# A change to a kernel

A Trainium2 kernel in raw Bass. Each change is traced through the code before it is run; then its result is given, and at the end why.

## The inputs

From the reference program:

~~~python
D_MODEL = 1024
BATCH = 1
SEQ = 512
DEPTH = 1
DEC_BATCH = 8
DEC_SEQ = 4
PAST_LEN = 4096
PAGE_SIZE = 128
D_MIX = D_MODEL
D_MLSTM = D_MIX // 2
MH = 4
DH = D_MLSTM // MH
D_S5 = D_MIX // 4
S5_CH = 16
S5_G = D_S5 // S5_CH
S5_P = 64
D_CONV = D_MIX - D_MLSTM - D_S5
CONV_W = 3
D_FF = ((8 * D_MODEL // 3 + 127) // 128) * 128
CHUNK = 64
EPS = 1e-6
SPLIT_SIZES = (D_MLSTM, D_MLSTM, D_MLSTM, D_MLSTM, MH, MH, D_S5, D_CONV, D_CONV, D_CONV)
PROJ_W = sum(SPLIT_SIZES)
kernel_name = "hymba_style_mlstm_s5_shortconv_macaron"
_drawn_inputs = setup_inputs
def setup_inputs(seed: int = 0) -> dict:
    key = jax.random.key(seed)
    ks = jax.random.split(key, 32)
    f32 = jnp.float32
    nrm = lambda k, shp, s: jax.random.normal(k, shp, f32) * s
    L = DEPTH
    a_im = jnp.broadcast_to(jnp.pi * jnp.arange(S5_P, dtype=f32), (L, S5_G, S5_P))
    fg_base = jnp.broadcast_to(jnp.linspace(3.0, 6.0, MH, dtype=f32), (L, MH))
    return {
        "x_prompt": nrm(ks[0], (BATCH, SEQ, D_MODEL), 1.0),
        "x_sample": nrm(ks[1], (DEC_BATCH, DEC_SEQ, D_MODEL), 1.0),
        "state_mlstm_C": nrm(ks[2], (L, DEC_BATCH, MH, DH, DH), 0.1),
        "state_mlstm_n": nrm(ks[3], (L, DEC_BATCH, MH, DH), 0.1),
        "state_mlstm_m": nrm(ks[4], (L, DEC_BATCH, MH), 0.5),
        "state_s5_re": nrm(ks[5], (L, DEC_BATCH, S5_G, S5_P), 0.5),
        "state_s5_im": nrm(ks[6], (L, DEC_BATCH, S5_G, S5_P), 0.5),
        "state_conv": nrm(ks[7], (L, DEC_BATCH, CONV_W - 1, D_CONV), 1.0),
        "ffn1_w1": nrm(ks[8], (L, D_MODEL, D_FF), D_MODEL ** -0.5),
        "ffn1_w3": nrm(ks[9], (L, D_MODEL, D_FF), D_MODEL ** -0.5),
        "ffn1_w2": nrm(ks[10], (L, D_FF, D_MODEL), D_FF ** -0.5),
        "ffn2_w1": nrm(ks[11], (L, D_MODEL, D_FF), D_MODEL ** -0.5),
        "ffn2_w3": nrm(ks[12], (L, D_MODEL, D_FF), D_MODEL ** -0.5),
        "ffn2_w2": nrm(ks[13], (L, D_FF, D_MODEL), D_FF ** -0.5),
        "norm_g": 1.0 + nrm(ks[14], (L, 6, D_MODEL), 0.02),
        "w_in": nrm(ks[15], (L, D_MODEL, PROJ_W), D_MODEL ** -0.5),
        "ig_bias": nrm(ks[16], (L, MH), 0.1),
        "fg_bias": fg_base + nrm(ks[17], (L, MH), 0.1),
        "s5_a_re": -0.5 + nrm(ks[18], (L, S5_G, S5_P), 0.01),
        "s5_a_im": a_im + nrm(ks[19], (L, S5_G, S5_P), 0.01),
        "s5_log_dt": jax.random.uniform(ks[20], (L, S5_G), f32, math.log(0.001), math.log(0.1)),
        "s5_b_re": nrm(ks[21], (L, S5_G, S5_P, S5_CH), (2 * S5_CH) ** -0.5),
        "s5_b_im": nrm(ks[22], (L, S5_G, S5_P, S5_CH), (2 * S5_CH) ** -0.5),
        "s5_c_re": nrm(ks[23], (L, S5_G, S5_CH, S5_P), (2 * S5_P) ** -0.5),
        "s5_c_im": nrm(ks[24], (L, S5_G, S5_CH, S5_P), (2 * S5_P) ** -0.5),
        "s5_d": nrm(ks[25], (L, D_S5), 1.0),
        "w_glu": nrm(ks[26], (L, D_S5, D_S5), D_S5 ** -0.5),
        "conv_w": nrm(ks[27], (L, CONV_W, D_CONV), CONV_W ** -0.5),
        "mix_g": 1.0 + nrm(ks[28], (L, D_MIX), 0.02),
        "w_out": nrm(ks[29], (L, D_MIX, D_MODEL), D_MIX ** -0.5),
    }
def setup_inputs(seed=0):
    import zlib
    import numpy as np
    out = dict(_drawn_inputs(seed))
    spreads = {}
    factors = {}
    for name, (base, spread) in spreads.items():
        noise = np.random.default_rng([zlib.crc32(name.encode()), seed]).standard_normal(out[name].shape)
        drawn = base * np.exp(spread * noise) if base else spread * noise
        out[name] = __import__('jax').numpy.asarray(drawn.astype(out[name].dtype))
    for name, factor in factors.items():
        out[name] = (out[name] * factor).astype(out[name].dtype)
    return out
~~~

## The kernel

This version passes the check below. Parts that the changes do not touch are left out, as marked.

~~~python
from contextlib import ExitStack
import numpy as np
import concourse.bass as bass
from concourse import mybir
F32 = mybir.dt.float32
F32R = mybir.dt.float32r
I32 = mybir.dt.int32
ALU = mybir.AluOpType
ACT = mybir.ActivationFunctionType
P = 128
D_MODEL, SEQ, DEC_BATCH, DEC_SEQ = 1024, 512, 8, 4
MH, DH, S5_G, S5_P, S5_CH, D_CONV, CONV_W = 4, 128, 16, 64, 16, 256, 3
D_FF = 2816
EPS = 1e-6
TS = DEC_BATCH * DEC_SEQ
T = SEQ + TS
HALF = T // 2
KD = D_MODEL // P
FT = D_FF // P
PARTS = (8, 8, 6)
assert sum(PARTS) == FT
UNIT = KD * P
NT = SEQ // P
NTT = NT + 1
# ... lines 25 to 27 left out
WBLK = [sum(SEQ - P * i for i in range(j)) for j in range(NT + 1)]
WCOL = WBLK[NT] + P
BIG = 3.0e38
MAGIC = 12582912.0
M_GATE, M_U, M_Q, M_K, M_V, M_CG, M_HC, M_BG, M_O, M_END = 0, 1, 3, 7, 11, 15, 17, 19, 21, 25
FFN_UNITS = 2 * FT + KD * len(PARTS)
MIX_BASE = FFN_UNITS
OUT_BASE = MIX_BASE + M_END
FFN2_BASE = OUT_BASE + KD
PRM = {}
# ... lines 38 to 41 left out
    PRM[_n] = (_at, _at + _w)
    _at += _w
NPRM = _at
# ... lines 45 to 49 left out
NCST = _at
NCST2 = MH * P + CH
PI_BELOW = 3.1415925
INV_2PI = 0.15915494309189535
C1, C2, C3 = 6.28125, 0.0019350051879882812, 3.0199159819e-07
LN2_HI, LN2_LO, LOG2E = 0.693359375, -2.12194440e-4, 1.4426950408889634
def build(nc, A):
    with ExitStack() as ctx:
        place = [(nc.sbuf_base + 31) // 32 * 32]
        def sb(name, shape, dt=F32, at=None):
            n = int(np.prod(shape[1:])) * 4
            if at is None:
                at = place[0]
                place[0] += (n + 31) // 32 * 32
            return nc.alloc_sbuf_tensor_at(name, shape, dt, offset=at)
        def sem(name):
            return ctx.enter_context(nc.semaphore(name))
        ps = ctx.enter_context(nc.psum_tensor("ps", [P, 8, 512], F32))
        psf = ps[:].rearrange("p b c -> p (b c)")
        x = sb("x", [P, KD, T])
        xh = sb("xh", [P, KD, T], F32R)
        xl = sb("xl", [P, KD, T], F32R)
# ... lines 72 to 74 left out
        act_t = sb("act_t", [P, 2, T])
# ... lines 76 to 81 left out
        prm = sb("prm", [P, NPRM])
        cst = sb("cst", [P, NCST])
        gpost = sb("gpost", [P, 3, KD])
        stat = sb("stat", [P, 64])
# ... lines 86 to 114 left out
        mbc_at = arena_at + 4 * used[0]
# ... lines 116 to 120 left out
        cols = mix("cols", 60)
# ... lines 122 to 128 left out
        ang = sb("ang", [P, 5, CH], at=arena_at + 4 * hid_end)
        angd = sb("angd", [P, SJ, CH], at=arena_at + 4 * (hid_end + 5 * CH))
# ... lines 131 to 136 stand in the diff
        sn = sb("sn", [P, 2, MH, P], at=y_at + 4 * 2048)
        vw = sb("vw", [P, 2, NT, P + 1], at=y_at + 4 * 3072)
# ... lines 139 to 146 left out
        prm_ = {n: prm[:, a:b] for n, (a, b) in PRM.items()}
        cst_ = {n: cst[:, a:b] for n, (a, b) in CST.items()}
        ident, ones = cst_["ident"], cst_["ones"]
        norm_g = prm_["norm_g"].rearrange("p (n k) -> p n k", n=6)
# ... lines 151 to 153 left out
        h0 = prm_["h0"].rearrange("p (r j b) -> p r j b", r=2, j=SJ)
        conv0 = prm_["conv0"].rearrange("p (c b w) -> p c b w", c=2, w=2)
# ... lines 156 to 161 stand in the diff
        def pair(b):
            return ps[:, b:b + 2, 0:HALF]
# ... lines 164 to 169 left out
        split_done = sem("split_done")
        unit_used = sem("unit_used")
# ... lines 172 to 177 stand in the diff
        h_lo = sem("h_lo")
# ... lines 179 to 181 left out
        xsq_ready = sem("xsq_ready")
        xsq_used = sem("xsq_used")
        x_new = sem("x_new")
        stat_done = sem("stat_done")
        var_ready = sem("var_ready")
# ... lines 187 to 192 stand in the diff
        out_dma = sem("out_dma")
        m_out = sem("m_out")
        dve_chain = sem("dve_chain")
        pool_chain = sem("pool_chain")
        s5_par = sem("s5_par")
# ... lines 198 to 242 left out
        block = ctx.enter_context(nc.Block())
# ... lines 244 to 277 stand in the diff
                if i == 22:
                    spe.wait_ge(hst_ready, SJ)
                    spe.wait_ge(prod_ready, SJ)
                    spe.dma_start(cs[:], A["cT"]).then_inc(cs_in, 16)
                    spe.wait_ge(s5_out, 1)
                    store(A["o_ps5"], s5o[:])
                    store(A["o_ss5"], s5so[:])
                if i == 24:
# ... lines 286 to 293 stand in the diff
            spe.wait_ge(st_evac, MH)
# ... lines 295 to 301 stand in the diff
                store(A["o_yT"][:, kk], x[:, kk])
            spe.wait_ge(m_out, 16)
# ... lines 304 to 318 stand in the diff
                if last:
                    act.wait_ge(y_evac, yb + m + 3)
                    act.wait_ge(ysq_used, qb + m + 1)
                    nc.scalar.activation(act_t[:, s], y[:, m, :], ACT.Square).then_inc(ysq_ready, 1)
            def angles(n):
                for _ in range(n):
                    j = cnt["e"]
                    cnt["e"] += 1
                    act.wait_ge(ang_ready, j + 1)
                    nc.scalar.activation(ei[:, j], angd[:, j], ACT.Sin, scale=2 * PI_BELOW).then_inc(e_sin, 1)
                    nc.scalar.activation(er[:, j], angd[:, j], ACT.Sin, scale=PI_BELOW).then_inc(e_sin, 1)
                    act.wait_ge(e_sin, 3 * j + 2)
                    nc.scalar.activation(er[:, j], er[:, j], ACT.Square).then_inc(e_sin, 1)
            def ffn(f, u0, hb, yb, qb, before):
                prev = before
                for p, n in enumerate(PARTS):
                    last = p == len(PARTS) - 1
# ... lines 336 to 338 left out
                    split(u0, u0 % 2, half(0))
                    prev[0]()
# ... lines 341 to 360 stand in the diff
                            down_evac(2 * i - 2 + c, c, yb, qb, last)
                    prev = [lambda yb=yb, last=last: down_evac(6, 0, yb, qb, last),
                            lambda yb=yb, last=last: down_evac(7, 1, yb, qb, last)]
                    u0 = u1 + KD
# ... lines 365 to 370 stand in the diff
                act.wait_ge(var_ready, n + 1)
                nc.scalar.activation(stat[:, 8:8 + w], stat[:, 0:w], ACT.Sqrt).then_inc(std_ready, 1)
            def square(src, wait):
                n = cnt["sq"]
                cnt["sq"] += 1
                wait()
                if n >= 2:
                    act.wait_ge(xsq_used, n - 1)
                nc.scalar.activation(act_t[:, n % 2], src, ACT.Square).then_inc(xsq_ready, 1)
            def hi_part(kk):
                e = cnt["xs"]
                cnt["xs"] += 1
                act.wait_ge(xf_ready, e + 1)
                nc.scalar.copy(xh[:, kk], dve_t[:, e % 2]).then_inc(xh_ready, 1)
            def pre_norm(n_x):
                for kk in range(KD):
                    if n_x is None:
                        square(x[:, kk], lambda: act.wait_ge(x_in[kk // 2], 16))
                    else:
                        square(x[:, kk], lambda: act.wait_ge(x_new, n_x + kk + 1))
# ... lines 391 to 399 stand in the diff
            mix_split(0)
            tail[0]()
# ... lines 402 to 527 left out
                out_sq(m - 2)
# ... lines 529 to 535 stand in the diff
            root()
        @block.vector
        def _(dve):
            V = nc.vector
            chain = [0]
            def link(ins):
                chain[0] += 1
                ins.then_inc(dve_chain, 1)
                dve.wait_ge(dve_chain, chain[0])
            def note(ins):
                chain[0] += 1
# ... lines 547 to 560 stand in the diff
            def down_evac(m, s, yb, qb, u, p, last, banks):
                dve.wait_ge(unit_used, u + 3)
                if p == 0:
                    V.tensor_copy(halves(y[:, m, :]), pair(banks)).then_inc(y_evac, 1)
                else:
                    dve.wait_ge(y_evac, yb + m - KD + 3)
                    V.tensor_tensor(halves(y[:, m, :]), pair(banks), halves(y[:, m, :]), ALU.add).then_inc(y_evac, 1)
                if last:
# ... lines 569 to 575 stand in the diff
                    lo_part(u0, u0 % 2)
                    prev[0]()
# ... lines 578 to 595 stand in the diff
                            m = 2 * i - 2 + c
                            down_evac(m, c, yb, qb, u1 + m, p, last, 2 * c)
                    prev = [lambda yb=yb, p=p, last=last, u1=u1: down_evac(6, 0, yb, qb, u1 + 6, p, last, 0),
                            lambda yb=yb, p=p, last=last, u1=u1: down_evac(7, 1, yb, qb, u1 + 7, p, last, 2)]
                    u0 = u1 + KD
# ... lines 601 to 603 left out
            def scale_col(bank, width):
                n = cnt["norm"]
                cnt["norm"] += 1
                dve.wait_ge(stat_done, n + 1)
                V.tensor_scalar(stat[:, 0:NTT], ps[:, bank, 0:NTT], 1.0 / width, EPS, ALU.mult, ALU.add).then_inc(var_ready, 1)
                dve.wait_ge(std_ready, n + 1)
                V.reciprocal(stat[:, 16:16 + NTT], stat[:, 8:8 + NTT]).then_inc(rcol_ready, 1)
                dve.wait_ge(bc_done, n + 1)
# ... lines 612 to 614 left out
            def scaled(tiles):
                last = None
                for kk, write in tiles:
# ... lines 618 to 625 left out
                    last = (kk, e)
                lo_of(*last)
            def pre_norm(g):
                scale_col(3, D_MODEL)
                bc = psf[:, 6 * 512:6 * 512 + T]
                def write(kk):
# ... lines 632 to 639 stand in the diff
                        note(V.tensor_tensor(y[:, kk], y[:, kk], bc, ALU.mult))
                        done = chain[0]
                    if kk:
                        dve.wait_ge(dve_chain, before)
                        V.scalar_tensor_tensor(x[:, kk - 1], y[:, kk - 1], gpost[:, g, kk - 1:kk], x[:, kk - 1],
                                               ALU.mult, ALU.add).then_inc(x_new, 1)
                    before = done
            V.memset(stat[:, 56:57], 0.0).then_inc(split_done, 2)
            V.memset(stat[:, 57:58], 0.0).then_inc(unit_used, 2)
            V.memset(stat[:, 58:59], 0.0).then_inc(h_ready, 2)
            V.memset(stat[:, 59:60], 0.0).then_inc(y_evac, 2)
# ... lines 651 to 657 stand in the diff
                link(V.tensor_scalar(par(S0), src, LOG2E, MAGIC, ALU.mult, ALU.add))
                link(V.tensor_scalar(par(S0), par(S0), -MAGIC, None, ALU.add))
                link(V.tensor_scalar(par(S0), par(S0), -126.0, 127.0, ALU.max, ALU.min))
                link(V.scalar_tensor_tensor(par(S1), par(S0), -LN2_HI, src, ALU.mult, ALU.add))
                link(V.scalar_tensor_tensor(par(S1), par(S0), -LN2_LO, par(S1), ALU.mult, ALU.add))
                link(V.tensor_scalar(par(S2), par(S1), 1.0 / 5040, None, ALU.mult))
                for c in (720, 120, 24, 6, 2, 1):
                    link(V.scalar_tensor_tensor(par(S2), par(S2), 1.0 / c, par(S1), ALU.add, ALU.mult))
                link(V.tensor_scalar(par(S3).bitcast(I32), par(S0), 127.0, 8388608.0, ALU.add, ALU.mult))
                link(V.scalar_tensor_tensor(out, par(S2), 1.0, par(S3), ALU.add, ALU.mult))
            def reduce(out, src, parts):
# ... lines 669 to 705 stand in the diff
                    gate.n += 1
                    ins.then_inc(gv, 1)
# ... lines 708 to 922 left out
            def out_evac(m):
# ... lines 924 to 927 left out
                V.tensor_tensor(acc[:], acc[:], act_t[:, m % 2], ALU.add).then_inc(ysq_used, 1)
            for m in range(2, KD):
                u = OUT_BASE + m
                lo_part(u, u % 2)
# ... lines 932 to 944 stand in the diff
            chain = [0]
            def link(ins):
                chain[0] += 1
                ins.then_inc(pool_chain, 1)
                pool.wait_ge(pool_chain, chain[0])
            def note(ins):
                chain[0] += 1
                ins.then_inc(pool_chain, 1)
            def settle():
                pool.wait_ge(pool_chain, chain[0])
            def signal(s_):
                settle()
                G.memset(stat[:, 61:62], 0.0).then_inc(s_, 1)
            def par(r):
# ... lines 959 to 965 stand in the diff
                turns, whole, rest, small = (ang[:, n] for n in range(4))
# ... lines 967 to 1094 left out
                                     sbc[:, h, DEC_SEQ - 1::DEC_SEQ].unsqueeze(2).to_broadcast([P, DEC_BATCH, P]), ALU.mult))
                signal(cdec_ready)
# ... lines 1097 to 1104 stand in the diff
                    for i, (w, a) in enumerate(((wh, a_hi), (wh, a_lo), (wl, a_hi))):
                        for s in range(2):
# ... lines 1107 to 1125 stand in the diff
                            pe.wait_ge(split_done, u0 + 2 * i + c + 3)
                            pe.wait_ge(y_evac, yb + 2 * i + c + 1)
                            unit((u0 + c) % 2, 2 * c, n, hh, hl,
                                 (lambda kk: pe.wait_ge(h_lo, hb + kk + 1)) if c == 0 else None)
                    u0 += KD
                    hb += n
                    yb += KD
            def token_sums(src, bank, first, last):
                for c in range(NTT):
                    lo = P * c if c < NT else LAST
# ... lines 1136 to 1167 stand in the diff
            def gate_spread():
                pe.wait_ge(gv, 13)
                pe.wait_ge(ga, 8)
                pe.wait_ge(bus_evac, 4)
                for h in range(MH):
                    ins = mm(ps[:, 4 + h, :], sel[0:MH, h * P:(h + 1) * P], row(R_M, 0, SEQ), start=True, stop=True)
# ... lines 1174 to 1258 left out
            for h in range(MH):
# ... lines 1260 to 1270 stand in the diff
            for h in range(MH + 1):
                if h < MH:
# ... lines 1273 to 1280 left out
                    for b in range(DEC_BATCH):
                        c = slice(b * DEC_SEQ, (b + 1) * DEC_SEQ)
                        ins = mm(ps[:, 5, c], cs[:, h, b], qs[:, c], start=(b == 0), stop=False, skip_group_check=True)
                    ins.then_inc(inter_done, 1)
                    pe.wait_ge(st_evac, h)
                    pe.wait_ge(vw_ready, h + 1)
                    mm(ps[:, 7, :], sn[0:TS, 0, h], vbig[0:TS, 0:4].rearrange("p b d -> p (b d)"), start=True, stop=True)\
# ... lines 1288 to 1294 stand in the diff
                        .then_inc(cps_done, 1)
                    pe.wait_ge(p_ready, h + 1)
                    pe.wait_ge(xf_ready, 2 * KD + 4 + max(h - 1, 0))
                    for jb in range(NT):
                        mm(ps[:, 3 + h % 2, P * jb:], vn[:, h, jb], wgt[:, h, WBLK[jb]:WBLK[jb + 1]], start=(jb == 0),
                           stop=(jb == NT - 1), skip_group_check=True)
                    own = wgt[0:TS, h, WBLK[NT]:]
                    mm(ps[:, 5, 0:TS], sn[0:TS, 1, h], own[:, P - TS:], start=False, stop=True, skip_group_check=True)
                    for a in range(NT):
                        for jb in range(a + 1):
                            at = WBLK[jb] + P * (a - jb)
                            mm(ps[:, 5, TS + a:TS + a + 1], wgt[:, h, at:at + P], ones, start=False, stop=(jb == a),
                               skip_group_check=True)
                    mm(ps[:, 5, TS + NT:TS + NTT], own, ones[0:TS], start=False, stop=False, skip_group_check=True)
# ... lines 1309 to 1315 stand in the diff
                        mm(ps[:, 7, 0:P + 1], kn[:, h, a], vw[:, h % 2, a], start=(a == 0), stop=(a == NT - 1))
                    mm(ps[:, 7, P + 8:P + 8 + DEC_BATCH], sn[0:TS, 0, h], wkm[0:TS, h], start=True, stop=True)\
                        .then_inc(st_done, 1)
            for m in range(KD):
                u = OUT_BASE + m
                pe.wait_ge(split_done, u + 3)
                if m == 0:
                    pe.wait_ge(xf_ready, 3 * KD)
# ... lines 1324 to 1330 stand in the diff
    return w.reshape(rows, P, cols, P).transpose(2, 1, 0, 3).reshape(cols, P, rows * P)
# ... lines 1332 to 1359 left out
    xs = np.concatenate([np.asarray(i["x_prompt"])[0], np.asarray(i["x_sample"]).reshape(TS, D_MODEL)])
    out["xT"] = _features(xs)
    for f in range(2):
        w1, w3, w2 = (g(f"ffn{f + 1}_{w}") for w in ("w1", "w3", "w2"))
# ... lines 1364 to 1367 left out
    at = np.cumsum([0, dm, dm, dm, dm, MH, MH, 256, 256, 256, 256])
# ... lines 1369 to 1372 left out
    out["win"] = _tiles(np.concatenate([gate, u_, q_, k_, v_, c_, h_, b_, o_], axis=1), KD, M_END)
    order = lambda a: np.concatenate([a[768:1024], a[512:768], a[0:512]])
    out["wout"] = _tiles(order(g("w_out")), KD, KD)
    prm = np.zeros((P, NPRM), np.float32)
# ... lines 1377 to 1408 left out
    A = {n: nc.dram_tensor(n, a.shape, F32, kind="ExternalInput").ap() for n, a in arrays.items()}
    for n, shape in _OUTS.items():
        A[n] = nc.dram_tensor(n, shape, F32, kind="ExternalOutput").ap()
# ... lines 1412 to 1426 left out
~~~

## The check

Each version is built for the chip and then run in the instruction-level simulator with its race detector on. The run must end, and the outputs must be finite and agree with the reference within bounds. A version can fail by a data race, a semaphore race, a deadlock, NaN or inf, wrong values, a read of memory that it has not written, or a refusal by the build. The simulator fills memory that was never written with NaN and refuses most reads of bytes that still belong to an earlier tile.

## Change 1, to the kernel above

~~~diff
--- before.py
+++ after.py
@@ -131,6 +131,7 @@
         cst2 = sb("cst2", [P, NCST2], at=cg_at)
         sel, tpos = cst2[:, 0:MH * P], cst2[:, MH * P:]
         acc = sb("acc", [P, T], at=mbc_at)
+        bcs = sb("bcs", [P, T], at=mbc_at + 4 * T)
         pst = sb("pst", [P, MH, P + 1], at=hs_at)
         rows = sb("rows", [P, 8, T], at=y_at)
         kn = sb("kn", [P, MH, NT, P], at=y_at)
@@ -156,6 +157,7 @@
         n0 = prm_["n0"].rearrange("p (h b) -> p h b", h=MH)
         m0 = prm_["m0"][0:MH, :]
         R_G, R_F, R_E, R_B, R_GM, R_M, R_KEEP, R_BND = range(8)
+        R_IN = 24
         LRE, DT, THETA, MAG, FF, FHI, FLO, IDEN, AR, AI, FRE, FIM, S0, S1, S2, S3, S4, S5 = range(18)
         def halves(t):
             return t.rearrange("p (a c) -> p a c", a=2)
@@ -172,6 +174,8 @@
         xf_ready = sem("xf_ready")
         xh_ready = sem("xh_ready")
         xl_ready = sem("xl_ready")
+        a_ready = sem("a_ready")
+        bc_evac = sem("bc_evac")
         silu_ready = sem("silu_ready")
         h_ready = sem("h_ready")
         h_hi = sem("h_hi")
@@ -187,6 +191,8 @@
         std_ready = sem("std_ready")
         rcol_ready = sem("rcol_ready")
         bc_done = sem("bc_done")
+        gain_in = sem("gain_in")
+        cst_in = sem("cst_in")
         prm_in = sem("prm_in")
         x_in = [sem(f"x_in{i}") for i in range(4)]
         cs_in = sem("cs_in")
@@ -244,34 +250,41 @@
         OUTS_N = [0]
         @block.sync
         def _(spe):
-            spe.dma_start(prm[:], A["prm"]).then_inc(prm_in, 16)
-            for i in range(4):
-                spe.dma_start(x[:, 2 * i:2 * i + 2], A["xT"][:, 2 * i:2 * i + 2]).then_inc(x_in[i], 16)
-            spe.dma_start(cst[:], A["cst"]).then_inc(prm_in, 16)
-            spe.dma_start(cst2[:], A["cst2"]).then_inc(prm_in, 16)
-            def load(u, par, src, half_u, cols=UNIT):
+            def load(u, par, src, cols=UNIT):
                 spe.wait_ge(split_done, u + 1)
                 spe.dma_start(raw[par][:, 0:cols], src).then_inc(raw_full[par], 16)
             def ffn(f, u0):
                 w13, w2 = A[f"w13_{f}"], A[f"w2_{f}"]
                 k0 = 0
                 for n in PARTS:
-                    with spe.Fori(0, n) as i:
+                    first = 1 if f == 0 and k0 == 0 else 0
+                    with spe.Fori(first, n) as i:
                         for c in range(2):
-                            load(u0 + 2 * i + c, (u0 + c) % 2, w13[2 * k0 + 2 * i + c], None)
+                            load(u0 + 2 * i + c, (u0 + c) % 2, w13[2 * k0 + 2 * i + c])
                     u0 += 2 * n
                     with spe.Fori(0, KD // 2) as i:
                         for c in range(2):
-                            load(u0 + 2 * i + c, (u0 + c) % 2, w2[2 * i + c, :, k0 * P:(k0 + n) * P], None, n * P)
+                            load(u0 + 2 * i + c, (u0 + c) % 2, w2[2 * i + c, :, k0 * P:(k0 + n) * P], n * P)
                     u0 += KD
                     k0 += n
             def store(dst, src):
                 spe.dma_start(dst, src).then_inc(out_dma, 16)
                 OUTS_N[0] += 1
+            gains = slice(0, PRM["norm_g"][1])
+            spe.dma_start(prm[:, gains], A["prm"][:, gains]).then_inc(gain_in, 16)
+            spe.dma_start(x[:, 0:2], A["xT"][:, 0:2]).then_inc(x_in[0], 16)
+            load(0, 0, A["w13_0"][0])
+            for i in range(1, 4):
+                spe.dma_start(x[:, 2 * i:2 * i + 2], A["xT"][:, 2 * i:2 * i + 2]).then_inc(x_in[i], 16)
+                if i == 1:
+                    spe.dma_start(cst[:], A["cst"]).then_inc(cst_in, 16)
+            load(1, 1, A["w13_0"][1])
+            spe.dma_start(prm[:, gains.stop:], A["prm"][:, gains.stop:]).then_inc(prm_in, 16)
+            spe.dma_start(cst2[:], A["cst2"]).then_inc(prm_in, 16)
             ffn(0, 0)
             for i in range(M_END):
                 u = MIX_BASE + i
-                load(u, u % 2, A["win"][i], None)
+                load(u, u % 2, A["win"][i])
                 if i == 9:
                     spe.wait_ge(gv, 13)
                     spe.dma_start(A["o_m"], row(R_E, SEQ - 1, T)).then_inc(m_out, 16)
@@ -286,8 +299,8 @@
                     spe.wait_ge(outc_ready, 2)
                     store(A["o_pconv"], zp[:, :, SEQ:SEQ + 2])
                     store(A["o_sconv"], zs[:, :, :, DEC_SEQ:DEC_SEQ + 2])
-            load(OUT_BASE, OUT_BASE % 2, A["wout"][0], None)
-            load(OUT_BASE + 1, (OUT_BASE + 1) % 2, A["wout"][1], None)
+            load(OUT_BASE, OUT_BASE % 2, A["wout"][0])
+            load(OUT_BASE + 1, (OUT_BASE + 1) % 2, A["wout"][1])
             for h in range(MH):
                 spe.wait_ge(cps_used, 2 * h + 2)
                 store(A["o_sC"][:, h], cs[:, h])
@@ -295,7 +308,7 @@
             store(A["o_pC"], pst[:])
             store(A["o_sn"], nst[:])
             for m in range(2, KD):
-                load(OUT_BASE + m, (OUT_BASE + m) % 2, A["wout"][m], None)
+                load(OUT_BASE + m, (OUT_BASE + m) % 2, A["wout"][m])
             ffn(1, FFN2_BASE)
             for kk in range(KD):
                 spe.wait_ge(x_new, 2 * KD + kk + 1)
@@ -304,15 +317,15 @@
             spe.wait_ge(out_dma, 16 * OUTS_N[0])
         @block.scalar
         def _(act):
-            cnt = {"norm": 0, "xs": 0, "ysq": 0, "e": 0, "sq": 0}
+            cnt = {"norm": 0, "xs": 0, "bc": 0, "e": 0, "sq": 0}
             def split(u, par, half, cols=UNIT):
                 act.wait_ge(raw_full[par], 16 * (half + 1))
                 act.wait_ge(unit_used, u + 1)
                 nc.scalar.copy(wh[par][:, 0:cols], raw[par][:, 0:cols]).then_inc(hi_done, 1)
-            def up_evac(hm, m, s, u_w3, mi):
-                act.wait_ge(unit_used, u_w3 + 3)
-                act.wait_ge(h_ready, hm + 1)
-                nc.scalar.activation(halves(act_t[:, s]), pair(4 * s), ACT.Silu).then_inc(silu_ready, 1)
+            def silu(hm, s):
+                act.wait_ge(a_ready, hm + 1)
+                nc.scalar.activation(act_t[:, s], act_t[:, s], ACT.Silu).then_inc(silu_ready, 1)
+            def hidden_hi(hm, s, mi):
                 act.wait_ge(h_ready, hm + 3)
                 nc.scalar.copy(hh[:, mi, :], dve_t[:, s]).then_inc(h_hi, 1)
             def down_evac(m, s, yb, qb, last):
@@ -341,20 +354,28 @@
                     split(u0 + 1, (u0 + 1) % 2, half(1))
                     prev[1]()
                     split(u0 + 2, u0 % 2, half(2))
+                    if p == 0:
+                        scales_out()
+                    silu(hb, 0)
                     split(u0 + 3, (u0 + 1) % 2, half(3))
-                    up_evac(hb, 0, 0, u0 + 1, 0)
+                    hidden_hi(hb, 0, 0)
                     with act.Fori(1, n // 2) as i:
                         for c in range(4):
                             split(u0 + 4 * i + c, (u0 + c) % 2, (u0 + c) // 2 + 2 * i)
+                            mi, s = 2 * i - 1 + c // 2, (c // 2 + 1) % 2
                             if c % 2:
-                                mi = 2 * i - 1 + c // 2
-                                up_evac(hb + mi, None, (c // 2 + 1) % 2, u0 + 2 * mi + 1, mi)
+                                hidden_hi(hb + mi, s, mi)
+                            else:
+                                silu(hb + mi, s)
                     u1 = u0 + 2 * n
-                    if f == 0:
-                        angles((2, 1, 1)[p])
+                    if f == 0 and p:
+                        angles(2)
                     split(u1, u1 % 2, u1 // 2, n * P)
+                    silu(hb + n - 1, 1)
                     split(u1 + 1, (u1 + 1) % 2, (u1 + 1) // 2, n * P)
-                    up_evac(hb + n - 1, None, 1, u1 - 1, n - 1)
+                    hidden_hi(hb + n - 1, 1, n - 1)
+                    if last:
+                        sqrt_table()
                     with act.Fori(1, KD // 2) as i:
                         for c in range(2):
                             split(u1 + 2 * i + c, (u1 + c) % 2, (u1 + c) // 2 + i, n * P)
@@ -365,6 +386,8 @@
                     hb += n
                     yb += KD
                 return prev
+            def sqrt_table():
+                nc.scalar.activation(stat[0:1, 62:63], stat[0:1, 62:63], ACT.Sqrt)
             def root(w=NTT):
                 n = cnt["norm"]
                 cnt["norm"] += 1
@@ -391,9 +414,23 @@
                 root()
                 for kk in range(KD):
                     hi_part(kk)
-            nothing = [lambda: None, lambda: None]
-            pre_norm(None)
-            tail = ffn(0, 0, 0, 0, 0, nothing)
+            def inputs(g, ready):
+                for kk in range(KD):
+                    ready(kk)
+                    nc.scalar.activation(xh[:, kk], x[:, kk], ACT.Copy, scale=norm_g[:, g, kk:kk + 1]).then_inc(xh_ready, 1)
+                    cnt["xs"] += 1
+                    square(x[:, kk], lambda: None)
+                root()
+            def scales_out():
+                cnt["bc"] += 1
+                act.wait_ge(bc_done, cnt["norm"])
+                nc.scalar.copy(bcs[:], psf[:, 6 * 512:6 * 512 + T]).then_inc(bc_evac, 1)
+            def x_loaded(kk):
+                if kk == 0:
+                    act.wait_ge(gain_in, 16)
+                    sqrt_table()
+                act.wait_ge(x_in[kk // 2], 16)
+            tail = ffn(0, 0, 0, 0, 0, [lambda: None, lambda: inputs(0, x_loaded)])
             def mix_split(i):
                 u = MIX_BASE + i
                 split(u, u % 2, u // 2)
@@ -529,7 +566,7 @@
             def before_ffn2():
                 out_sq(7)
                 root()
-                pre_norm(KD)
+                inputs(4, lambda kk: act.wait_ge(x_new, KD + kk + 1))
             tail = ffn(1, FFN2_BASE, FT, 32, 2 * KD, [lambda: out_sq(6), before_ffn2])
             tail[0]()
             tail[1]()
@@ -547,14 +584,18 @@
                 ins.then_inc(dve_chain, 1)
             def settle():
                 dve.wait_ge(dve_chain, chain[0])
-            cnt = {"norm": 0, "xs": 0, "ysq": 0}
+            cnt = {"norm": 0, "xs": 0, "bc": 0}
             def lo_part(u, par, cols=UNIT):
                 dve.wait_ge(hi_done, u + 1)
                 V.tensor_tensor(wl[par][:, 0:cols], raw[par][:, 0:cols], wh[par][:, 0:cols].bitcast(F32),
                                 ALU.subtract).then_inc(split_done, 1)
-            def up_evac(hm, s, u_w3, mi):
+            def up_first(hm, s, u):
+                dve.wait_ge(unit_used, u + 3)
+                dve.wait_ge(h_ready, hm + 1)
+                V.tensor_tensor(halves(act_t[:, s]), pair(4 * s), halves(bcs[:]), ALU.mult).then_inc(a_ready, 1)
+            def up_second(hm, s, u, mi):
                 dve.wait_ge(silu_ready, hm + 1)
-                dve.wait_ge(unit_used, u_w3 + 3)
+                dve.wait_ge(unit_used, u + 3)
                 V.tensor_tensor(halves(dve_t[:, s]), pair(4 * s + 2), halves(act_t[:, s]), ALU.mult).then_inc(h_ready, 1)
                 dve.wait_ge(h_hi, hm + 1)
                 V.tensor_tensor(hl[:, mi, :], dve_t[:, s], hh[:, mi, :].bitcast(F32), ALU.subtract).then_inc(h_lo, 1)
@@ -569,7 +610,7 @@
                     dve.wait_ge(ysq_ready, qb + m + 1)
                     dve.wait_ge(ysq_used, qb + m + 2)
                     V.tensor_tensor(acc[:], acc[:], act_t[:, s], ALU.add).then_inc(ysq_used, 1)
-            def ffn(f, u0, hb, yb, qb, before):
+            def ffn(f, u0, hb, yb, qb, before, between=lambda p, n: None):
                 prev = before
                 for p, n in enumerate(PARTS):
                     last = p == len(PARTS) - 1
@@ -578,18 +619,29 @@
                     lo_part(u0 + 1, (u0 + 1) % 2)
                     prev[1]()
                     lo_part(u0 + 2, u0 % 2)
+                    if p == 0:
+                        cnt["bc"] += 1
+                        dve.wait_ge(bc_evac, cnt["bc"])
+                    up_first(hb, 0, u0)
+                    between(p, 0)
                     lo_part(u0 + 3, (u0 + 1) % 2)
-                    up_evac(hb, 0, u0 + 1, 0)
+                    up_second(hb, 0, u0 + 1, 0)
+                    between(p, 1)
                     with dve.Fori(1, n // 2) as i:
                         for c in range(4):
                             lo_part(u0 + 4 * i + c, (u0 + c) % 2)
+                            mi, s = 2 * i - 1 + c // 2, (c // 2 + 1) % 2
                             if c % 2:
-                                mi = 2 * i - 1 + c // 2
-                                up_evac(hb + mi, (c // 2 + 1) % 2, u0 + 2 * mi + 1, mi)
+                                up_second(hb + mi, s, u0 + 2 * mi + 1, mi)
+                            else:
+                                up_first(hb + mi, s, u0 + 2 * mi)
                     u1 = u0 + 2 * n
                     lo_part(u1, u1 % 2, n * P)
+                    up_first(hb + n - 1, 1, u1 - 2)
+                    between(p, 2)
                     lo_part(u1 + 1, (u1 + 1) % 2, n * P)
-                    up_evac(hb + n - 1, 1, u1 - 1, n - 1)
+                    up_second(hb + n - 1, 1, u1 - 1, n - 1)
+                    between(p, 3)
                     with dve.Fori(1, KD // 2) as i:
                         for c in range(2):
                             lo_part(u1 + 2 * i + c, (u1 + c) % 2, n * P)
@@ -632,8 +684,37 @@
                     return lambda out: V.scalar_tensor_tensor(out, x[:, kk], norm_g[:, g, kk:kk + 1], bc, ALU.mult,
                                                               ALU.mult).then_inc(xf_ready, 1)
                 scaled([(kk, write(kk)) for kk in range(KD)])
-            def post_norm(g):
-                scale_col(6, D_MODEL)
+            def inputs(g, ready):
+                for kk in range(KD):
+                    ready(kk)
+                    dve.wait_ge(xh_ready, cnt["xs"] + 1)
+                    V.scalar_tensor_tensor(xl[:, kk], x[:, kk], norm_g[:, g, kk:kk + 1], xh[:, kk].bitcast(F32), ALU.mult,
+                                           ALU.subtract).then_inc(xl_ready, 1)
+                    cnt["xs"] += 1
+                token_scale(7, D_MODEL, R_IN)
+            def token_scale(bank, width, at):
+                n = cnt["norm"]
+                cnt["norm"] += 1
+                dve.wait_ge(stat_done, n + 1)
+                V.tensor_scalar(stat[:, 0:NTT], ps[:, bank, 0:NTT], 1.0 / width, EPS, ALU.mult, ALU.add).then_inc(var_ready, 1)
+                dve.wait_ge(std_ready, n + 1)
+                r_in = stat[:, at:at + NTT]
+                V.reciprocal(r_in, stat[:, 8:8 + NTT]).then_inc(rcol_ready, 1)
+                dve.wait_ge(rcol_ready, n + 1)
+                link(V.scalar_tensor_tensor(stat[:, at + 8:at + 8 + NTT], r_in, 1.0 / D_MODEL, r_in, ALU.mult, ALU.mult))
+            def ffn_scale(bank):
+                n = cnt["norm"]
+                cnt["norm"] += 1
+                dve.wait_ge(stat_done, n + 1)
+                link(V.tensor_tensor(stat[:, 0:NTT], ps[:, bank, 0:NTT], stat[:, R_IN + 8:R_IN + 8 + NTT], ALU.mult))
+                V.tensor_scalar(stat[:, 0:NTT], stat[:, 0:NTT], 1.0, EPS, ALU.mult, ALU.add).then_inc(var_ready, 1)
+                dve.wait_ge(std_ready, n + 1)
+                link(V.reciprocal(stat[:, 8:8 + NTT], stat[:, 8:8 + NTT]))
+                V.tensor_tensor(stat[:, 16:16 + NTT], stat[:, 8:8 + NTT], stat[:, R_IN:R_IN + NTT], ALU.mult)\
+                    .then_inc(rcol_ready, 1)
+                dve.wait_ge(bc_done, n + 1)
+            def post_norm(g, scale):
+                scale()
                 bc = psf[:, 4 * 512:4 * 512 + T]
                 for kk in range(KD + 1):
                     if kk < KD:
@@ -651,7 +732,7 @@
             V.memset(stat[:, 60:61], 0.0).then_inc(ysq_used, 2)
             note(V.memset(acc[:], 0.0))
             note(V.memset(cbd[:], 0.0))
-            note(V.memset(stat[:, 63:64], 0.0))
+            note(V.memset(stat[:, 62:64], 0.0))
             def par(r):
                 return s5p[:, r, :]
             def exp_to(out, src):
@@ -669,37 +750,47 @@
                 link(V.scalar_tensor_tensor(out, par(S0), -parts[0], src, ALU.mult, ALU.add))
                 for c in parts[1:]:
                     link(V.scalar_tensor_tensor(out, par(S0), -c, out, ALU.mult, ALU.add))
-            dve.wait_ge(prm_in, 48)
-            settle()
             a_im = prm_["a_im"]
-            link(V.tensor_scalar(par(LRE), prm_["a_re"], -1e-4, None, ALU.min))
-            exp_to(par(DT), prm_["log_dt"])
-            link(V.tensor_tensor(par(THETA), a_im, par(DT), ALU.mult))
-            link(V.tensor_tensor(par(S4), par(LRE), par(DT), ALU.mult))
-            exp_to(par(MAG), par(S4))
-            link(V.tensor_scalar(par(S0), par(THETA), INV_2PI, MAGIC, ALU.mult, ALU.add))
-            link(V.tensor_scalar(par(S0), par(S0), -MAGIC, None, ALU.add))
-            reduce(par(S4), par(THETA), (C1, C2, C3))
-            link(V.tensor_scalar(par(FF), par(S4), INV_2PI, None, ALU.mult))
-            link(V.tensor_scalar(par(S0), par(FF), 4096.0, MAGIC, ALU.mult, ALU.add))
-            link(V.tensor_scalar(par(FHI), par(S0), -MAGIC, 1.0 / 4096, ALU.add, ALU.mult))
-            link(V.tensor_copy(par(S0), par(FHI)))
-            reduce(par(S5), par(S4), (C1, C2, C3))
-            link(V.tensor_scalar(par(FLO), par(S5), INV_2PI, None, ALU.mult))
-            link(V.tensor_tensor(par(S0), par(LRE), par(LRE), ALU.mult))
-            link(V.tensor_tensor(par(S1), a_im, a_im, ALU.mult))
-            link(V.tensor_tensor(par(S0), par(S0), par(S1), ALU.add))
-            link(V.tensor_scalar(gpost[:, 0], norm_g[:, 1], 0.5, None, ALU.mult))
-            link(V.tensor_scalar(gpost[:, 1], norm_g[:, 3], 1.0, None, ALU.mult))
-            link(V.tensor_scalar(gpost[:, 2], norm_g[:, 5], 0.5, None, ALU.mult))
-            V.reciprocal(par(IDEN), par(S0)).then_inc(s5_par, 1)
-            pre_norm(0)
-            tail = ffn(0, 0, 0, 0, 0, [lambda: None, lambda: None])
+            def s5_scalars(p, n):
+                if p:
+                    return
+                if n == 0:
+                    dve.wait_ge(prm_in, 32)
+                    settle()
+                    note(V.tensor_scalar(gpost[:, 0], norm_g[:, 1], 0.5, None, ALU.mult))
+                    note(V.tensor_scalar(gpost[:, 1], norm_g[:, 3], 1.0, None, ALU.mult))
+                    note(V.tensor_scalar(gpost[:, 2], norm_g[:, 5], 0.5, None, ALU.mult))
+                    link(V.tensor_scalar(par(LRE), prm_["a_re"], -1e-4, None, ALU.min))
+                    exp_to(par(DT), prm_["log_dt"])
+                elif n == 1:
+                    link(V.tensor_tensor(par(THETA), a_im, par(DT), ALU.mult))
+                    link(V.tensor_tensor(par(S4), par(LRE), par(DT), ALU.mult))
+                    exp_to(par(MAG), par(S4))
+                elif n == 2:
+                    link(V.tensor_scalar(par(S0), par(THETA), INV_2PI, MAGIC, ALU.mult, ALU.add))
+                    link(V.tensor_scalar(par(S0), par(S0), -MAGIC, None, ALU.add))
+                    reduce(par(S4), par(THETA), (C1, C2, C3))
+                    link(V.tensor_scalar(par(FF), par(S4), INV_2PI, None, ALU.mult))
+                    link(V.tensor_scalar(par(S0), par(FF), 4096.0, MAGIC, ALU.mult, ALU.add))
+                    link(V.tensor_scalar(par(FHI), par(S0), -MAGIC, 1.0 / 4096, ALU.add, ALU.mult))
+                    link(V.tensor_copy(par(S0), par(FHI)))
+                    reduce(par(S5), par(S4), (C1, C2, C3))
+                    link(V.tensor_scalar(par(FLO), par(S5), INV_2PI, None, ALU.mult))
+                else:
+                    link(V.tensor_tensor(par(S0), par(LRE), par(LRE), ALU.mult))
+                    link(V.tensor_tensor(par(S1), a_im, a_im, ALU.mult))
+                    link(V.tensor_tensor(par(S0), par(S0), par(S1), ALU.add))
+                    V.reciprocal(par(IDEN), par(S0)).then_inc(s5_par, 1)
+            def x_loaded(kk):
+                if kk == 0:
+                    dve.wait_ge(gain_in, 16)
+                dve.wait_ge(x_in[kk // 2], 16)
+            tail = ffn(0, 0, 0, 0, 0, [lambda: None, lambda: inputs(0, x_loaded)], s5_scalars)
             lo_part(MIX_BASE, MIX_BASE % 2)
             tail[0]()
             lo_part(MIX_BASE + 1, (MIX_BASE + 1) % 2)
             tail[1]()
-            post_norm(0)
+            post_norm(0, lambda: ffn_scale(6))
             pre_norm(2)
             def gate(s):
                 def step(ins):
@@ -932,13 +1023,13 @@
                 out_evac(m - 2)
             def before_ffn2():
                 out_evac(7)
-                post_norm(1)
-                link(V.memset(acc[:], 0.0))
-                pre_norm(4)
+                post_norm(1, lambda: scale_col(6, D_MODEL))
+                note(V.memset(acc[:], 0.0))
+                inputs(4, lambda kk: None)
             tail = ffn(1, FFN2_BASE, FT, 32, 2 * KD, [lambda: out_evac(6), before_ffn2])
             tail[0]()
             tail[1]()
-            post_norm(2)
+            post_norm(2, lambda: ffn_scale(6))
         @block.gpsimd
         def _(pool):
             G = nc.gpsimd
@@ -959,7 +1050,7 @@
                 return s5p[:, r, :]
             def madd(out, src, a, b):
                 return G.tensor_scalar(out, src, a, b, ALU.mult, ALU.add)
-            pool.wait_ge(prm_in, 48)
+            pool.wait_ge(prm_in, 32)
             pool.wait_ge(s5_par, 1)
             tp = tpos
             for j in range(SJ):
@@ -1097,8 +1188,8 @@
         @block.tensor
         def _(pe):
             mm = nc.tensor.matmul
-            cnt = {"norm": 0, "sq": 0, "post": 0}
-            def unit(par, bank, n, a_hi, a_lo, wait_k=None):
+            cnt = {"norm": 0, "sq": 0, "post": 0, "bc": 0}
+            def unit(par, bank, n, a_hi, a_lo, wait_k=None, after_k=None):
                 for kk in range(n):
                     if wait_k:
                         wait_k(kk)
@@ -1107,19 +1198,31 @@
                             last = mm(ps[:, bank + s, 0:HALF], w[par][:, kk * P:(kk + 1) * P],
                                       a[:, kk, s * HALF:(s + 1) * HALF], start=(kk == 0 and i == 0),
                                       stop=(kk == n - 1 and i == 2))
+                    if after_k and kk < n - 1:
+                        after_k(kk)
                 last.then_inc(unit_used, 1)
+                if after_k:
+                    after_k(n - 1)
             def ffn(u0, hb, yb, e0):
+                def up(u, h, c, wait_k=None, after_k=None):
+                    pe.wait_ge(split_done, u + c + 3)
+                    if c % 2 == 0:
+                        pe.wait_ge(h_ready, h + c // 2 + 1)
+                    unit((u0 + c) % 2, 2 * c, KD, xh, xl, wait_k, after_k)
                 for p, n in enumerate(PARTS):
-                    with pe.Fori(0, n // 2) as i:
+                    if p == 0:
+                        up(u0, hb, 0, lambda kk: pe.wait_ge(xl_ready, e0 + kk + 1), lambda kk: squares(kk, KD, 7))
+                        up(u0, hb, 1)
+                        spread(R_IN, 6, 7, 0)
+                        up(u0, hb, 2)
+                        cnt["bc"] += 1
+                        pe.wait_ge(bc_evac, cnt["bc"])
+                        up(u0, hb, 3)
+                    with pe.Fori(1 if p == 0 else 0, n // 2) as i:
                         for c in range(4):
-                            par, s = (u0 + c) % 2, c // 2
-                            pe.wait_ge(split_done, u0 + 4 * i + c + 3)
-                            if c % 2 == 0:
-                                pe.wait_ge(h_ready, hb + 2 * i + s + 1)
-                            if s == 0 and p:
+                            if c < 2 and p:
                                 pe.wait_ge(y_evac, yb + 1 + c)
-                            first = p == 0 and c == 0
-                            unit(par, 2 * c, KD, xh, xl, (lambda kk: pe.wait_ge(xl_ready, e0 + kk + 1)) if first else None)
+                            up(u0 + 4 * i, hb + 2 * i, c)
                     u0 += 2 * n
                     with pe.Fori(0, KD // 2) as i:
                         for c in range(2):
@@ -1136,32 +1239,32 @@
                     ins = mm(ps[:, bank, c:c + 1], src[:, lo:lo + P], ones, start=(first and c == 0), stop=last,
                              skip_group_check=True)
                 return ins
-            def squares(n, bank):
-                for i in range(n):
-                    pe.wait_ge(xsq_ready, cnt["sq"] + 1)
-                    ins = token_sums(act_t[:, cnt["sq"] % 2], bank, i == 0, i == n - 1)
-                    cnt["sq"] += 1
-                    ins.then_inc(xsq_used, 1)
-                mm(ps[:, bank, NTT:NTT + 1], ident, ones, start=False, stop=True, skip_group_check=True).then_inc(stat_done, 1)
-            def spread(bank, bank_s, col_s):
+            def squares(i, n, bank):
+                pe.wait_ge(xsq_ready, cnt["sq"] + 1)
+                token_sums(act_t[:, cnt["sq"] % 2], bank, i == 0, i == n - 1).then_inc(xsq_used, 1)
+                cnt["sq"] += 1
+                if i == n - 1:
+                    mm(ps[:, bank, NTT:NTT + 1], ident, ones, start=False, stop=True, skip_group_check=True)\
+                        .then_inc(stat_done, 1)
+            def spread(col, bank, bank_s, col_s):
                 n = cnt["norm"]
                 cnt["norm"] += 1
                 pe.wait_ge(rcol_ready, n + 1)
                 for c in range(NTT):
                     w = P if c < NT else TS
                     out = ps[:, bank, P * c:P * c + P] if c < NT else ps[:, bank_s, col_s:col_s + TS]
-                    ins = mm(out, stat[:, 16 + c:17 + c].to_broadcast([P, P]), ident[:, P - w:P], start=True, stop=True)
+                    ins = mm(out, stat[:, col + c:col + 1 + c].to_broadcast([P, P]), ident[:, P - w:P], start=True, stop=True)
                 ins.then_inc(bc_done, 1)
             def pre_norm():
-                squares(KD, 3)
-                spread(6, 7, 0)
+                for kk in range(KD):
+                    squares(kk, KD, 3)
+                spread(16, 6, 7, 0)
             def post_norm():
                 cnt["post"] += KD
                 pe.wait_ge(ysq_used, cnt["post"] + 2)
                 token_sums(acc, 6, True, True).then_inc(stat_done, 1)
-                spread(4, 5, 0)
-            pe.wait_ge(prm_in, 48)
-            pre_norm()
+                spread(16, 4, 5, 0)
+            pe.wait_ge(cst_in, 16)
             ffn(0, 0, 0, 0)
             post_norm()
             pre_norm()
@@ -1260,11 +1363,13 @@
                 ins = nc.tensor.transpose(ps[0:TS, 7, h * P:(h + 1) * P], v[:, h, SEQ:], ident)
             ins.then_inc(nat_done, 1)
             pe.wait_ge(nat_evac, 2 * MH + 2)
-            squares(2, 6)
-            spread(3, 6, 8)
+            for c in range(2):
+                squares(c, 2, 6)
+            spread(16, 3, 6, 8)
             pe.wait_ge(xf_ready, 2 * KD + 2)
-            squares(2, 6)
-            spread(3, 6, 8)
+            for c in range(2):
+                squares(c, 2, 6)
+            spread(16, 3, 6, 8)
             pe.wait_ge(t_evac, M_END)
             pe.wait_ge(glu_sig, 2)
             pe.wait_ge(cs_in, 16)
@@ -1288,7 +1393,7 @@
                         .then_inc(cps_done, 1)
                 if h:
                     pe.wait_ge(xf_ready, 2 * KD + 4 + h - 1)
-                    squares(1, 6)
+                    squares(0, 1, 6)
                 if h < MH:
                     pe.wait_ge(cps_used, 2 * h + 1)
                     mm(ps[:, 7, :], sn[0:TS, 0, h], vbig[0:TS, 4:8].rearrange("p b d -> p (b d)"), start=True, stop=True)\
@@ -1309,7 +1414,7 @@
                     mm(ps[:, 5, TS + NT:TS + NTT], prodn[:], ones, start=False, stop=True, skip_group_check=True)\
                         .then_inc(num_done, 1)
                 if h:
-                    spread(3 + (h - 1) % 2, 6, 8)
+                    spread(16, 3 + (h - 1) % 2, 6, 8)
                 if h < MH:
                     pe.wait_ge(cps_used, 2 * h + 2)
                     for a in range(NT):
@@ -1324,7 +1429,6 @@
                 pe.wait_ge(y_evac, 24 + m + 1)
                 unit(u % 2, 2 * (m % 2), KD, xh, xl, (lambda kk: pe.wait_ge(xl_ready, 2 * KD + kk + 1)) if m == 0 else None)
             post_norm()
-            pre_norm()
             ffn(FFN2_BASE, FT, 32, 3 * KD)
             post_norm()
 def _tiles(w, rows, cols):
~~~

### Trace

1. The diff in order.
 - `bcs` is placed at `mbc_at + 4 * T`, behind `acc`; `R_IN = 24` names stat columns 24 to 28, with 32 to 36 for the squared form.
 - New semaphores are `a_ready`, `bc_evac`, `gain_in` and `cst_in`.
 - Sync splits the `prm` load, loads units 0 and 1 early and starts the first `Fori` at 1.
 - Scalar splits `up_evac` into `silu` and `hidden_hi`, adds `sqrt_table`, `inputs` and `scales_out`, drops `pre_norm(None)`, and moves `angles`.
 - Vector adds `up_first`, `up_second`, `inputs`, `token_scale`, `ffn_scale` and `s5_scalars`, and widens a memset to `stat[:, 62:64]`.
 - Gpsimd waits `prm_in` for 32.
 - Tensor interleaves `squares` in bank 7 with unit 0, spreads to banks 6 and 7, and removes two `pre_norm()` calls.

2. Loads. `load(0, ...)` waits `split_done >= 1`, and the first memset gives 2, so units 0 and 1 both start. The part 0 `Fori` then begins at `i=1` with unit 2, so no unit is loaded twice. `prm_in` receives two DMAs, total 32, and both remaining waiters ask for 32. `gain_in` and `cst_in` each have one DMA and a wait of 16. The Trainium skill's DMA page says only the full 16 means that the data landed, and these waits ask for it.

3. Does the first FFN start without a cycle? Scalar runs split 0, split 1 and `inputs`. For `kk=0` it raises `xh_ready` to 1, vector raises `xl_ready` to 1, and tensor runs the first slice and then `squares(0, 8, 7)`. At `kk=2` the scalar square waits `xsq_used >= 1`, which square 0 supplies. At `kk=7` `stat_done` reaches 1, `var_ready`, `std_ready` and `rcol_ready` reach 1, and `spread(R_IN, 6, 7, 0)` gives `bc_done` 1. Scalar split 2 needs `unit_used >= 3`, met by unit 0. `scales_out` copies to `bcs`, and `bc_evac` 1 frees unit 3. This part proceeds.

4. Banks. Unit 0 uses banks 0 and 1, unit 1 uses 2 and 3, unit 2 uses 4 and 5. The squares sit in bank 7, whose sums vector reads before `rcol_ready`. The spread writes 6 and 7 after that wait. Unit 3 writes 6 and 7 after `bc_evac`. In the second FFN unit 2 reuses bank 4, which `post_norm(1)` read. The `xl_ready` waits follow those reads through `x_new` and `xh_ready`. No bank conflict appears.

5. `up_first` and `up_second`. For `mi=0`, vector waits `unit_used >= 3`, `h_ready >= 1` and `bc_evac >= 1`. Slot 0 last held square 6, read before the matmul that ends unit 0. For loop trip `i=1, c=0`: `mi=1`, slot 1, unit 2, with `h_ready >= 2`. For `n=8`, the last is `mi=7`, slot 1, unit 14, after `lo_part(16)`. Tensor's reuse of a pair waits for `h_ready` of the tile two earlier, which follows both reads of that pair. The slots close.

6. Arithmetic. `h` carries one factor r too few, so y lacks r. `ffn_scale` forms sum times r squared over 1024, adds EPS, and multiplies the reciprocal root by r. That matches the reference norm. The linked writes order the same-engine reads.

7. `sqrt_table`. It reads and writes `stat[0:1, 62:63]`. Vector writes those bytes with `note(V.memset(stat[:, 62:64], 0.0))`, which raises only `dve_chain`. Does scalar wait on anything later than that memset? Its earlier waits are `raw_full`, `unit_used >= 1` and 2 (met by the earlier memset of column 57), and `gain_in`. None covers column 62, so the order is supplied only by time: the memset is issued near the start while scalar waits on DMAs. This is a possible race, and its weight is left to the last step.

8. `xf_ready`. The old first norm raised it through `pre_norm(0)`: `write` ends in `.then_inc(xf_ready, 1)` for eight tiles. The replacement `inputs` on vector ends in `.then_inc(xl_ready, 1)` and never touches `xf_ready`. Yet scalar's `inputs` runs `cnt["xs"] += 1` eight times. After the first FFN, scalar has `cnt["xs"] = 8` while `xf_ready` is 0.

9. Does a seed close that gap? The printed opening memsets raise `split_done`, `unit_used`, `h_ready`, `y_evac` and `ysq_used`, none of them `xf_ready`. The diff adds no other increment of it.

10. The mixer norm, `pre_norm(2)`. Scalar's squares and `root()` finish. Then `hi_part(0)` takes `e = 8` and runs `act.wait_ge(xf_ready, e + 1)`, a wait for 9. Vector's eight tiles can raise `xf_ready` to 8 at most. The next producers of `xf_ready` come after `scaled` returns, and `scaled` ends in `lo_of(*last)`. Part of `scaled` is left out, but its low part subtracts `xh`, which the scalar engine has yet to write. With `e = 8` that part needs `xh_ready` of 9 or more, and `xh_ready` stays at 8 because `hi_part(0)` is held. Vector and scalar wait on each other.

11. The tensor queue confirms the count. Its unchanged waits `xf_ready >= 2 * KD + 2` and `>= 3 * KD` still assume sixteen increments before the mixer's own tiles, while only eight now occur. By contrast `xh_ready` and `xl_ready` keep their totals, so `e0 = 3 * KD` for the second FFN still fits. The mismatch is confined to `xf_ready`.

12. Remaining places. The `angles` call that the diff changes takes 0 + 2 + 2 tiles where it took 2 + 1 + 1, four either way, and `s5_par` is raised in part 0 before them. Whether `bcs` overlaps another arena tensor in the first FFN rests on left-out placements, so no finding follows.

13. Weighing. The missing `xf_ready` increments stop the kernel on every schedule at the first `hi_part` of the mixer norm. The column 62 access is earlier but is separated widely in time, so it ranks second as a possible race report. The forecast is a hang between scalar's wait for 9 and vector's wait for the high part.

Verdict before the run: it deadlocks (chance of passing: 3 in 100).

### Result

The version failed with a data race.

~~~text
RaceCondition: Single-core race (core 0)
READ(stat_66) without proper synchronization with prior op WRITE(stat_66) which is DVE instruction #8, but this READ is only synchronized with DVE instructions through #2.
Prior Instruction I-1843 : DVE Memset out=[dt.float32@stat_66_set+62:[[64, 128], [1, 2]]] mode=Const constant=0  update:S[dve_chain]++1
Current Instruction I-585 : ACT Activation wait:S[gain_in]>=16 out=[dt.float32@stat_66_set+62:[[64, 1], [1, 1]]] in=[dt.float32@stat_66_set+62:[[64, 1], [1, 1]], 0, 1, 0] func=ActivationFunctionType.Sqrt 
~~~

## Trying a fix

Step 7 found it: DVE #8, the memset of columns 62 and 63, raises only `dve_chain`, while the ACT Sqrt, waiting `gain_in>=16`, is ordered through DVE #2, the `unit_used` seed. Steps 8 to 11 add eight missing `xf_ready` increments. A column 62 memset seeding `xf_ready` mends both.

~~~diff
--- before.py
+++ after.py
@@ -429,4 +429,5 @@
                 if kk == 0:
                     act.wait_ge(gain_in, 16)
+                    act.wait_ge(xf_ready, KD)
                     sqrt_table()
                 act.wait_ge(x_in[kk // 2], 16)
@@ -733,5 +734,6 @@
             note(V.memset(acc[:], 0.0))
             note(V.memset(cbd[:], 0.0))
-            note(V.memset(stat[:, 62:64], 0.0))
+            V.memset(stat[:, 62:63], 0.0).then_inc(xf_ready, KD)
+            note(V.memset(stat[:, 63:64], 0.0))
             def par(r):
                 return s5p[:, r, :]
~~~

Scalar's wait for `xf_ready >= 8` now follows the column 62 memset, and no other increment can fill it before the mixer norm. There `hi_part(0)` waits for 9, which the first tile supplies, and tensor's waits for 18 and 24 fit again. `dve_chain` keeps its counts. The risks are a single increment of 8, where the printed seeds use 2, and an overlap of `bcs` or stat columns 24 to 36 with left-out uses. Passing is likelier than not. Chance of passing: 77 in 100.

The patched version passed the check.

The run confirms that the patched version passes, both hunks together; it was not run on a chip. The patch cures the fault for the check: scalar's wait needs the column 62 memset. It gives up little: the first eight counts of `xf_ready` stand for no tile. A wait for `dve_chain >= 3` before the first Sqrt would likely order the pair too, but would leave `xf_ready` eight short. The seed was not tested alone. That the seed also fits the mixer norm rests partly on left-out lines, `scaled` among them; the pass bears out the whole, not each count.

## Why change 1 failed

The rule comes from the message: a read needs a synchronised path from the prior write, whatever the time between them. An increment attached to an engine instruction fires on its completion, by the Trainium skill's PSUM page. Before the change the memset covered column 63 alone, and no printed scalar line touched column 62. The Sqrt's result there is read only by later calls of `sqrt_table()`, whose results nothing printed uses.

On a chip. Only the checker objects to this; by the code and the pages no harm to the result on a chip follows (not run).

The trace in hindsight. Step 7 found the exact pair and the right insufficient waits, then step 13 ranked it second because it was "separated widely in time". That was the error. The detector asks for an ordering path, and DMA latency is none. The path is missing on every schedule, and scalar meets `sqrt_table()` during the first FFN's inputs, long before the first `hi_part` of the mixer.

Steps 8 to 11 describe a second fault. The first norm no longer raises `xf_ready`, yet `hi_part` waits for `e + 1` with `e = 8`. The count is right by the printed lines and a hang is likely, though `scaled` is printed only in part, but no run showed it: the race stopped the failing version first, and the patched version already carries the seed of 8.

To carry over. When a change adds an access to bytes that another engine writes, be it only a dummy activation, check that a path of semaphore waits orders it after that very write. If none does, rank the race by where it is met in the program, not by how far apart in time the two accesses seem.
